# Two-branch gated linear attention block with adaptive modulation and RMS normalisation

A Trainium2 kernel in raw Bass, and a series of changes to it. Each change is traced through the code, then its result is given.

The kernel walks over blocks of 512 tokens, and each block streams 60 weight slots through the rings `w_raw`, `w_hi` and `w_lo`. The sync queue loads weights and tokens, the scalar engine makes the high part of each slot, the vector engine makes the low part, and the tensor engine forms each slot's product in three passes into the PSUM banks `A` and `F`. Small matmuls and transposes for the gates, states and outputs are placed between slots by `hosted`. The gpsimd engine writes constants and computes inverse roots for the normalisations. All order between engines comes from semaphores, most of whose targets `Signal.at(b, n)` computes from the block number and a count within the block.

## The inputs

The reference program's inputs, by name, type and shape:

~~~text
x: float32 [1, 4096, 1024]
c: float32 [1, 1024]
norm_w: float32 [1, 1024]
ada_w: float32 [1, 1024, 3072]
ada_b: float32 [1, 3072]
w_in: float32 [1, 1024, 5648]
gla_wa2: float32 [1, 16, 256]
gla_ba: float32 [1, 256]
gla_norm_w: float32 [1, 128]
hgrn_gamma: float32 [1, 512]
hgrn_norm_w: float32 [1, 128]
merge_b: float32 [1, 2048]
w_up_gla: float32 [1, 512, 1024]
w_up_hgrn: float32 [1, 512, 1024]
w_out: float32 [1, 1024, 1024]
final_norm_w: float32 [1024]
~~~

## The kernel

This version passes the check below. Parts that the changes do not touch are left out, as marked.

~~~python
import concourse.bass as bass
from concourse import mybir
from contextlib import ExitStack
P = 128
D = 1024
KT = D // P
T = 512
NT = T // P
CHUNK = 64
NC_BLK = T // CHUNK
LR = 16
GKW = 256
GW = GKW + LR
HEADS = 4
EPS = 1e-6
RAW, RING = 4, 3
SLOT_W = 4 * GW
F0, GK0, I0, GV0, GQ0, HQ0, GZ0, HZ0, MG0 = 0, 4, 6, 10, 14, 16, 20, 24, 28
MG_SLOT, UP_SLOT, _s = {}, {}, MG0
for _j in range(KT):
    for _g in range(2):
        MG_SLOT[_s] = (_j, _g)
# ... lines 23 to 29 left out
SLOTS = OUT0 + 8
UP_AT = {j: s for s, j in UP_SLOT.items()}
MG_AT = {v: s for s, v in MG_SLOT.items()}
STEP_AT = [GZ0 - 1 + i for i in range(8)]
XT_AT = [53, 54, 56, 57]
assert SLOTS == 60 and SLOTS % RAW == 0 and SLOTS % RING == 0
ACT_LINKS, DVE_LINKS = 14, 25
def slot_width(s):
    return SLOT_W if GK0 <= s < I0 else 1024
class Signal:
    def __init__(self, sem, per, head=0):
        self.sem, self.per, self.head = sem, per, head
    def at(self, b, n):
        return b * self.per + (self.head + n)
def build(nc, x, mod_in, cols, rows, w_stream, ada, out):
    fp32, f32r = mybir.dt.float32, mybir.dt.float32r
    ALU, ACT, AX = mybir.AluOpType, mybir.ActivationFunctionType, mybir.AxisListType
    NB = x.shape[0] // T
    ctx = ExitStack()
    with ctx:
        base = nc.sbuf_base
        top = [(base + 31) // 32 * 32]
        def sb(name, shape, dt, at=None):
            size = 4
            for n in shape[1:]:
                size *= n
            if at is None:
                at = top[0]
                top[0] = (at + size + 31) // 32 * 32
            return nc.alloc_sbuf_tensor_at(name, shape, dt, offset=at)
        def here():
            return top[0]
        def sem(name):
            return ctx.enter_context(nc.semaphore(name))
        def signal(name, per, head=0):
            return Signal(sem(name), per, head)
# ... lines 66 to 89 left out
        q_h = sb("q_h", [P, HEADS, T], fp32)
        xn = sb("xn", [P, 2, D], fp32, at=q_at)
        q_g = sb("q_g", [P, 2, T], fp32)
        oraw_at = here()
        o_tm = sb("o_tm", [P, NT, 2 * 512], fp32)
        xy = sb("xy", [P, NT, D], fp32, at=oraw_at)
        S_h = sb("S_h", [P, 2, HEADS, P], fp32)
        S_g = sb("S_g", [P, 2, 2, 2, P], fp32)
        a_cols = sb("a_cols", [P, 6, NC_BLK], fp32)
        gates_at = here()
        gates = sb("gates", [P, 2, 2, T], fp32)
        lrT = sb("lrT", [LR, T], fp32, at=gates_at)
        h_tmp_at = here()
        h_tmp = sb("h_tmp", [P, KT, P], fp32)
        a_rows = sb("a_rows", [NC_BLK, 768], fp32, at=h_tmp_at)
        row_bc = sb("row_bc", [P, 4, 512], fp32)
        c1, c2, c3 = row_bc[:, 0, :], row_bc[:, 1, :], row_bc[:, 2, :]
        ba_bc = row_bc[:, 3, 0:GKW]
        gate_bc = sb("gate_bc", [P, D], fp32)
        fnw_bc = sb("fnw_bc", [P, D], fp32)
        ident = sb("ident", [P, P], fp32)
        tri = sb("tri", [P, 2, P], fp32)
        ind = sb("ind", [P, 2, NT, NC_BLK], fp32)
        wa2 = sb("wa2", [LR, GKW], fp32)
        n_cols = cols.shape[1]
        col = sb("col", [P, n_cols], fp32)
        cT, norm_w, merge_b, nw = col[:, 0:8], col[:, 8:16], col[:, 16:32], col[:, 32:34]
        a_col = sb("a_col", [P, KT], fp32)
        s_col = sb("s_col", [P, 2 * KT], fp32)
        small = sb("small", [P, 8], fp32)
        c_act = sb("c_act", [P, KT], fp32)
        mhalf = sb("mhalf", [P, 16], fp32)
        ssq = sb("ssq", [P, 2, 16], fp32)
        rstd = sb("rstd", [P, 2, 16], fp32)
        x_ss = sb("x_ss", [P, NT], fp32)
        x_rs = sb("x_rs", [P, NT], fp32)
        y_ss = sb("y_ss", [P, NT], fp32)
        y_rs = sb("y_rs", [P, NT], fp32)
        assert top[0] <= nc.sbuf_usable_end, (top[0], nc.sbuf_usable_end)
        def bank(name):
            return ctx.enter_context(nc.psum_tensor(name, [P, 512], fp32))
        A = [bank(f"A{i}") for i in range(4)]
        F = [bank(f"F{i}") for i in range(2)]
        R = [bank(f"R{i}") for i in range(2)]
        raw_in = [signal(f"raw_in{r}", SLOTS // RAW * 16) for r in range(RAW)]
        w_hi_done = signal("w_hi_done", SLOTS)
        w_split = signal("w_split", SLOTS)
        slot_done = signal("slot_done", SLOTS)
        a_done = signal("a_done", 24)
        f_copied = signal("f_copied", 4)
        gk_copied = signal("gk_copied", 4)
# ... lines 141 to 163 left out
        kdec_g_ready = signal("kdec_g_ready", 1)
        gend_done, a_rows_ready = signal("gend_done", 1), signal("a_rows_ready", 2)
        aT_done, a_ready = signal("aT_done", 1), signal("a_ready", 1)
        dS_done, S_ready = signal("dS_done", 8), signal("S_ready", 8)
        o_done, o_copied = signal("o_done", 8), signal("o_copied", 8)
        o_sq, ssq_done = signal("o_sq", 8), signal("ssq_done", 8)
        rstd_ready = signal("rstd_ready", 2)
        og_ready = signal("og_ready", 2)
# ... lines 172 to 190 left out
        def wait_tile(eng, b, group, t, s):
            if t < 3:
                eng.wait_ge(a_done.sem, a_done.at(b, 3 * group + t + 1))
            else:
                eng.wait_ge(slot_done.sem, slot_done.at(b, s + 1))
        block = ctx.enter_context(nc.Block())
        @block.sync
        def _(sp):
            def load_w(s):
                r = s % RAW
                sp.dma_start(w_raw[:, r, 0:slot_width(s)],
                             w_stream[s, :, 0:slot_width(s)]).then_inc(raw_in[r].sem, 16)
            def load_x(nb, t):
                sp.dma_start(xn[:, t % 2, :],
                             x[bass.ds(nb * T + t * P, P), :]).then_inc(xn_in[t % 2].sem, 16)
# ... lines 206 to 228 left out
            def body(b, last):
                for s in range(SLOTS):
                    if not (last and s + RAW >= SLOTS):
                        sp.wait_ge(w_split.sem, w_split.at(b, s + 1))
                        load_w((s + RAW) % SLOTS)
                    if s == 38:
                        sp.wait_ge(slot_done.sem, slot_done.at(b, UP_AT[0] + 1))
                        sp.dma_start(xy[:, :, :], x[bass.ds(b * T, T), :]
                                     .rearrange("(t p) d -> p t d", p=P)).then_inc(xy_in.sem, 16)
                    if s in (39, 40) and not last:
                        load_x(b + 1, s - 39)
                    if s in (57, 58) and not last:
                        sp.wait_ge(xT_done.sem, xT_done.at(b + 1, s - 56))
                        load_x(b + 1, s - 55)
                for t in range(NT):
                    sp.wait_ge(y_ready.sem, y_ready.at(b, t + 1))
                    sp.dma_start(out[bass.ds(b * T + t * P, P), :], xy[:, t, :]).then_inc(out_stored.sem, 16)
            with sp.Fori(0, NB - 1) as b:
                body(b, False)
            body(NB - 1, True)
            sp.wait_ge(out_stored.sem, out_stored.at(NB, 0))
        @block.gpsimd
        def _(pool):
            links = [0]
            def link(ins):
                links[0] += 1
                ins.then_inc(pool_link, 1)
                pool.wait_ge(pool_link, links[0])
            link(nc.gpsimd.memset(ident[:, :], 0.0))
            link(nc.gpsimd.affine_select(out=ident[:, :], in_=ident[:, :], compare_op=ALU.not_equal, fill=1.0,
                                         base=0, pattern=[[-1, P]], channel_multiplier=1))
            for v, val in ((0, 1.0), (1, 1.0 / 16.0)):
                link(nc.gpsimd.memset(tri[:, v, :], val))
                link(nc.gpsimd.affine_select(out=tri[:, v, :], in_=tri[:, v, :], compare_op=ALU.is_gt, fill=0.0,
                                             base=0, pattern=[[-1, P]], channel_multiplier=1))
                link(nc.gpsimd.memset(tri[CHUNK:P, v, 0:CHUNK], 0.0))
                link(nc.gpsimd.memset(ind[:, v, :, :], 0.0))
                for t in range(NT):
                    for c in range(2):
                        link(nc.gpsimd.memset(ind[c * CHUNK:(c + 1) * CHUNK, v, t, 2 * t + c:2 * t + c + 1], val))
            link(nc.gpsimd.memset(mhalf[:, :], -0.5))
            link(nc.gpsimd.memset(S_h[:, :, :, :], 0.0))
            nc.gpsimd.memset(S_g[:, :, :, :, :], 0.0).then_inc(consts, 1)
            pw = [0]
            def inverse_root(dst, src, n, ready):
                k = dst.shape[1]
                nc.gpsimd.tensor_scalar(dst, src, 1.0 / n, EPS, ALU.mult, ALU.add).then_inc(pool_pow, 1)
                pw[0] += 1
                pool.wait_ge(pool_pow, pow_base(pw[0]))
                nc.gpsimd.tensor_tensor(dst, dst, mhalf[:, 0:k], ALU.pow).then_inc(ready.sem, 1)
            pow_base = lambda n: n
            def x_tile(nb, t):
                pool.wait_ge(x_sq.sem, x_sq.at(nb, t + 1))
                inverse_root(x_rs[:, t:t + 1], x_ss[:, t:t + 1], D, x_rstd)
            for t in range(NT):
                x_tile(0, t)
            head = pw[0]
            PER = 2 + 2 * NT
            def body(b, last):
                nonlocal pow_base
                pw[0] = 0
                pow_base = lambda n: b * PER + (head + n)
                for fam in range(2):
                    pool.wait_ge(ssq_done.sem, ssq_done.at(b, 4 * fam + 4))
                    inverse_root(rstd[:, fam, :], ssq[:, fam, :], P, rstd_ready)
                if not last:
                    for t in range(NT):
                        x_tile(b + 1, t)
                for t in range(NT):
                    pool.wait_ge(y_sq.sem, y_sq.at(b, t + 1))
                    inverse_root(y_rs[:, t:t + 1], y_ss[:, t:t + 1], D, y_rstd)
            with pool.Fori(0, NB - 1) as b:
                body(b, False)
            body(NB - 1, True)
        @block.scalar
        def _(act):
            AF = nc.scalar.activation
            link_at = [None, 0, 0]
            def link(ins):
                link_at[1] += 1
                ins.then_inc(act_link, 1)
                act.wait_ge(act_link, link_at[0] * ACT_LINKS + (link_at[2] + link_at[1])
                            if link_at[0] is not None else link_at[1])
            def split_hi(b, s):
                act.wait_ge(raw_in[s % RAW].sem, raw_in[s % RAW].at(b, (s // RAW + 1) * 16))
                n = slot_width(s)
                AF(w_hi[:, s % RING, 0:n], w_raw[:, s % RAW, 0:n], ACT.Copy).then_inc(w_hi_done.sem, 1)
            def x_square(nb, t):
                act.wait_ge(xn_in[t % 2].sem, xn_in[t % 2].at(nb, (t // 2 + 1) * 16))
                link(AF(gates[:, 0, :, :].rearrange("p a n -> p (a n)"), xn[:, t % 2, :], ACT.Square,
                        accum_out=x_ss[:, t:t + 1]))
                nc.scalar.activation(small[:, 0:1], x_ss[:, t:t + 1], ACT.Copy).then_inc(x_sq.sem, 1)
            def h_high(nb, t):
                act.wait_ge(h_affine.sem, h_affine.at(nb, t + 1))
                AF(h_hi[:, :, t * P:(t + 1) * P], h_tmp[:, :, :], ACT.Copy).then_inc(h_hi_done.sem, 1)
            act.wait_ge(const_in, 96)
            link(AF(c_act[:, :], cT, ACT.Sigmoid))
            nc.scalar.activation(small[:, 0:1], c_act[:, 0:1], ACT.Copy).then_inc(act_pre, 1)
            for t in (0, 1):
                x_square(0, t)
            act.wait_ge(dve_pre, 1)
            link(AF(c1, c1, ACT.Ln))
            AF(c2, c3, ACT.Ln).then_inc(act_pre, 1)
            for s in range(RING):
                split_hi(0, s)
            for t in range(NT):
                if t >= 2:
                    x_square(0, t)
                h_high(0, t)
            link_at[2] = link_at[1]
            def softplus_abs(buf, signals):
                link(AF(buf, buf, ACT.Abs))
                link(AF(buf, buf, ACT.Exp, scale=-1.0))
                AF(buf, buf, ACT.Ln, bias=1.0).then_inc(signals.sem, 1)
            flat = lambda t: t[:, :, :].rearrange("p t n -> p (t n)")
            def body(b, last):
                link_at[0], link_at[1] = b, 0
                for s in range(SLOTS):
# ... lines 347 to 370 left out
                    if GQ0 <= s < HQ0:
                        n = s - GQ0
                        AF(q_g[:, n, :], F[n % 2][:, :], ACT.Copy, scale=0.125).then_inc(gq_used.sem, 1)
                    if HQ0 <= s < GZ0:
                        n = s - HQ0
                        if n >= 2:
                            act.wait_ge(hq_used.sem, hq_used.at(b, n - 1))
                        AF(gates[:, 0, n % 2, :], F[n % 2][:, :], ACT.Sigmoid).then_inc(hq_sig.sem, 1)
                    if s in MG_SLOT:
                        j, g = MG_SLOT[s]
# ... lines 381 to 386 left out
                    if s in UP_SLOT:
                        j = UP_SLOT[s]
                        act.wait_ge(up_used.sem, up_used.at(b, j + 1))
                        AF(m_hi[:, j, :], gates[:, j % 2, 0, :], ACT.Copy).then_inc(m_hi_done.sem, 1)
                    if s == 4:
                        act.wait_ge(f_copied.sem, f_copied.at(b, 4))
                        link(AF(flat(t1), flat(z_f), ACT.Abs))
                    if s == 5:
                        link(AF(flat(t1), flat(t1), ACT.Exp, scale=-1.0))
                        AF(flat(t1), flat(t1), ACT.Ln, bias=1.0).then_inc(f_act.sem, 1)
                    if s == 9:
                        act.wait_ge(f_dve.sem, f_dve.at(b, 1))
                        link(AF(flat(t1), flat(t1), ACT.Abs))
                    if s == 10:
                        link(AF(flat(t1), flat(t1), ACT.Exp, scale=-1.0))
                        AF(flat(t1), flat(t1), ACT.Ln, bias=1.0).then_inc(f_act.sem, 1)
                    if s == 7:
                        act.wait_ge(lrT_done.sem, lrT_done.at(b, 1))
                        AF(lrT[:, :], R[0][0:LR, :], ACT.Copy).then_inc(lrT_copied.sem, 1)
                    if s == 11:
                        act.wait_ge(y_added.sem, y_added.at(b, 1))
                        link(AF(flat(t3), flat(y_g), ACT.Abs))
                        link(AF(flat(t3), flat(t3), ACT.Exp, scale=-1.0))
                        AF(flat(t3), flat(t3), ACT.Ln, bias=1.0).then_inc(g_act.sem, 1)
                    if s == 14:
# ... lines 412 to 415 left out
                    if s == 15:
                        act.wait_ge(grev_h_used.sem, grev_h_used.at(b, 4))
                        AF(flat(pk), flat(pk), ACT.Exp).then_inc(kexp_h.sem, 1)
                        act.wait_ge(gend_done.sem, gend_done.at(b, 1))
                        AF(a_rows[:, 0:512], R[0][0:NC_BLK, :], ACT.Exp).then_inc(a_rows_ready.sem, 1)
                        AF(a_rows[:, 512:768], R[1][0:NC_BLK, 0:GKW], ACT.Exp).then_inc(a_rows_ready.sem, 1)
                    for i in range(8):
                        if s == STEP_AT[i] + 1:
                            fam, t = divmod(i, 4)
                            if i == 0:
                                act.wait_ge(out_stored.sem, out_stored.at(b, 0))
                            act.wait_ge(o_done.sem, o_done.at(b, i + 1))
                            AF(o_tm[:, t, fam * 512:(fam + 1) * 512], (F[0] if i < 7 else R[0])[:, :],
                               ACT.Copy).then_inc(o_copied.sem, 1)
                            act.wait_ge(o_copied.sem, o_copied.at(b, i + 1))
                            if i:
                                act.wait_ge(ssq_done.sem, ssq_done.at(b, i))
                            AF(h_tmp[:, 0:4, :].rearrange("p a n -> p (a n)"),
                               o_tm[:, t, fam * 512:(fam + 1) * 512], ACT.Square).then_inc(o_sq.sem, 1)
                    for i in range(8):
                        if s == (29, 29, 29, 29, 30, 30, 31, 31)[i]:
                            fam, t = divmod(i, 4)
                            act.wait_ge(oT_done.sem, oT_done.at(b, i + 1))
                            src = A[t] if fam == 0 else R[t % 2]
                            AF(o_hi[:, 4 * fam:4 * fam + 4, t * P:(t + 1) * P],
                               src[:, :].rearrange("p (a n) -> p a n", a=4), ACT.Copy,
                               scale=nw[:, fam:fam + 1]).then_inc(o_hi_done.sem, 1)
                    if not last:
                        if s == 52:
                            act.wait_ge(m_split.sem, m_split.at(b, 8))
                            x_square(b + 1, 0)
                            act.wait_ge(x_sq.sem, x_sq.at(b + 1, 1))
                            x_square(b + 1, 1)
                        if s == 54:
                            h_high(b + 1, 0)
                        if s == 55:
                            act.wait_ge(x_sq.sem, x_sq.at(b + 1, 2))
                            x_square(b + 1, 2)
                            h_high(b + 1, 1)
                        if s == 56:
                            act.wait_ge(x_sq.sem, x_sq.at(b + 1, 3))
                            x_square(b + 1, 3)
                        if s == 57:
                            h_high(b + 1, 2)
                        if s == 58:
                            h_high(b + 1, 3)
                    if s == 59:
                        for t in range(NT):
                            act.wait_ge(y_sum.sem, y_sum.at(b, t + 1))
                            link(AF(gates[:, 1, :, :].rearrange("p a n -> p (a n)"), xy[:, t, :], ACT.Square,
                                    accum_out=y_ss[:, t:t + 1]))
                            nc.scalar.activation(small[:, 1:2], y_ss[:, t:t + 1], ACT.Copy).then_inc(y_sq.sem, 1)
                assert last or link_at[1] == ACT_LINKS, f"ACT_LINKS {link_at[1]}"
            with act.Fori(0, NB - 1) as b:
                body(b, False)
            body(NB - 1, True)
        @block.vector
        def _(dve):
            V = nc.vector
            link_at = [None, 0, 0]
            def link(ins):
                link_at[1] += 1
                ins.then_inc(dve_link, 1)
                dve.wait_ge(dve_link, link_at[0] * DVE_LINKS + (link_at[2] + link_at[1])
                            if link_at[0] is not None else link_at[1])
            def split_lo(b, s):
                dve.wait_ge(w_hi_done.sem, w_hi_done.at(b, s + 1))
                n = slot_width(s)
                V.tensor_tensor(w_lo[:, s % RING, 0:n], w_raw[:, s % RAW, 0:n],
                                w_hi[:, s % RING, 0:n].bitcast(fp32), ALU.subtract).then_inc(w_split.sem, 1)
            def x_norm(nb, t):
                dve.wait_ge(x_rstd.sem, x_rstd.at(nb, t + 1))
                V.tensor_scalar(xn[:, t % 2, :], xn[:, t % 2, :], x_rs[:, t:t + 1], None,
                                ALU.mult).then_inc(x_normed.sem, 1)
            def h_mod(nb, t):
                dve.wait_ge(xT_done.sem, xT_done.at(nb, t + 1))
                for k in range(KT):
                    last = V.tensor_scalar(h_tmp[:, k, :], R[k // 4][:, (k % 4) * P:(k % 4 + 1) * P],
                                           a_col[:, k:k + 1], s_col[:, k:k + 1], ALU.mult, ALU.add)
                last.then_inc(h_affine.sem, 1)
            def h_low(nb, t):
                dve.wait_ge(h_hi_done.sem, h_hi_done.at(nb, t + 1))
                V.tensor_tensor(h_lo[:, :, t * P:(t + 1) * P], h_tmp[:, :, :],
                                h_hi[:, :, t * P:(t + 1) * P].bitcast(fp32), ALU.subtract).then_inc(h_split.sem, 1)
                dve.wait_ge(h_split.sem, h_split.at(nb, t + 1))
            link(V.memset(small[:, 4:5], 0.0))
            dve.wait_ge(const_in, 96)
            dve.wait_ge(act_pre, 1)
            V.tensor_tensor(c_act[:, :], c_act[:, :], cT, ALU.mult).then_inc(c_ready, 1)
            link(V.tensor_tensor(c2, c1, c1, ALU.subtract))
            link(V.tensor_scalar(c2, c2, 1.0, None, ALU.add))
            link(V.reciprocal(c3, c2))
            link(V.tensor_tensor(c2, c2, c3, ALU.mult))
            link(V.tensor_tensor(c1, c2, c2, ALU.subtract))
            link(V.tensor_scalar(c1, c1, 0.0, 1.0 - 1e-6, ALU.max, ALU.min))
            link(V.tensor_scalar(c3, c1, -1.0, 1.0, ALU.mult, ALU.add))
            V.tensor_scalar(c1, c1, 1e-30, float(2 ** 50), ALU.max, ALU.mult).then_inc(dve_pre, 1)
            for t in (0, 1):
                x_norm(0, t)
            dve.wait_ge(act_pre, 2)
            link(V.tensor_scalar(c1, c1, -34.657359027997264, None, ALU.add))
            for n in range(6):
                dve.wait_ge(ada_pe, n + 1)
                V.tensor_tensor(mod_bc[:, n * 512:(n + 1) * 512], A[n % 4][:, :],
                                ada_b[:, n * 512:(n + 1) * 512], ALU.add).then_inc(ada_dve, 1)
            dve.wait_ge(ada_dve, 6)
            V.tensor_copy(gate_bc[:, :], mod_bc[:, 2 * D:3 * D])
# ... lines 523 to 526 left out
            link(V.tensor_scalar(a_col[:, :], s_col[:, KT:2 * KT], 1.0, None, ALU.add))
            V.tensor_tensor(a_col[:, :], a_col[:, :], norm_w, ALU.mult).then_inc(mod_ready, 1)
            dve.wait_ge(mod_ready, 1)
            for s in range(RING):
# ... lines 531 to 540 left out
            def over_tiles(row, n):
                return row.unsqueeze(1).broadcast_to([P, NT, n])
            def body(b, last):
                link_at[0], link_at[1] = b, 0
                for s in range(SLOTS):
                    if s in (GZ0 + 3, HZ0 + 3):
                        fam = (s - GZ0) // 4
                        for t in range(NT):
                            dve.wait_ge(z_sig.sem, z_sig.at(b, 4 * fam + t + 1))
                            V.tensor_tensor(v_g[:, t, :], A[t][:, :], v_g[:, t, :],
                                            ALU.mult).then_inc(z_used.sem, 1)
                    if s in (OUT0 + 3, OUT0 + 7):
                        n = (s - OUT0) // 4
                        if n == 0:
                            dve.wait_ge(xy_in.sem, xy_in.at(b, 16))
                        for t in range(NT):
                            wait_tile(dve, b, 6 + n, t, s)
                            cols_ = slice(n * 512, (n + 1) * 512)
                            y_tmp = q_g[:, t % 2, :]
                            V.tensor_tensor(y_tmp, A[t][:, :], gate_bc[:, cols_], ALU.mult).then_inc(out_used.sem, 1)
                            dve.wait_ge(out_used.sem, out_used.at(b, 4 * n + t + 1))
                            ins = V.tensor_tensor(xy[:, t, cols_], xy[:, t, cols_], y_tmp, ALU.add)
# ... lines 563 to 567 left out
                    if HQ0 <= s < GZ0:
                        n = s - HQ0
                        dve.wait_ge(hq_sig.sem, hq_sig.at(b, n + 1))
                        V.scalar_tensor_tensor(out=q_h[:, n, :], in0=F[n % 2][:, :], scalar=float(P) ** -0.5,
                                               in1=gates[:, 0, n % 2, :], op0=ALU.mult,
                                               op1=ALU.mult).then_inc(hq_used.sem, 1)
                    if s in UP_SLOT:
                        j = UP_SLOT[s]
# ... lines 576 to 581 left out
                        V.tensor_tensor(gates[:, j % 2, 0, :], gates[:, j % 2, 0, :], gates[:, j % 2, 1, :],
                                        ALU.add).then_inc(up_used.sem, 1)
                    if not (last and s + RING >= SLOTS):
                        split_lo(b if s + RING < SLOTS else b + 1, (s + RING) % SLOTS)
# ... lines 586 to 601 left out
                    if s == 11:
                        dve.wait_ge(f_act.sem, f_act.at(b, 2))
                        V.tensor_tensor(z_f[:, :, :], z_f[:, :, :], t1[:, :, :],
                                        ALU.add).then_inc(log_f_ready.sem, 1)
                    if s == 9:
                        dve.wait_ge(y_done.sem, y_done.at(b, 1))
# ... lines 608 to 621 left out
                    if s == 15:
                        dve.wait_ge(kexp_g.sem, kexp_g.at(b, 2))
                        V.tensor_tensor(gklr[:, :, 0:GKW], gklr[:, :, 0:GKW], t3[:, :, :],
                                        ALU.mult).then_inc(kdec_g_ready.sem, 1)
                    if s == 16:
                        dve.wait_ge(kexp_h.sem, kexp_h.at(b, 1))
                        V.tensor_tensor(kdec_h[:, :, :], pk[:, :, :], over_tiles(c3, 512),
                                        ALU.mult).then_inc(kdec_h_ready.sem, 1)
                    if s == 18:
                        dve.wait_ge(aT_done.sem, aT_done.at(b, 1))
# ... lines 632 to 634 left out
                    for i in range(8):
# ... lines 636 to 659 left out
                        if s == STEP_AT[i] + 2:
                            fam, t = divmod(i, 4)
                            dve.wait_ge(o_sq.sem, o_sq.at(b, i + 1))
                            V.tensor_reduce(out=ssq[:, fam, 4 * t:4 * t + 4], in_=h_tmp[:, 0:4, :],
                                            axis=AX.X, op=ALU.add).then_inc(ssq_done.sem, 1)
                    for fam, at in ((0, GZ0 + 3), (1, HZ0 + 3)):
                        if s == at + 1:
                            dve.wait_ge(z_used.sem, z_used.at(b, 4 * fam + 4))
                            dve.wait_ge(rstd_ready.sem, rstd_ready.at(b, fam + 1))
                            o_fam = o_tm[:, :, fam * 512:(fam + 1) * 512]
                            for t in range(NT):
# ... lines 671 to 674 left out
                            link(ins)
                            V.tensor_tensor(o_fam, o_fam, v_g[:, :, :], ALU.mult).then_inc(og_ready.sem, 1)
                    for i in range(8):
                        if s == (29, 29, 29, 29, 30, 30, 31, 31)[i]:
# ... lines 679 to 681 left out
                            for hh in range(1):
                                dst = o_hi[:, 4 * fam:4 * fam + 4, t * P:(t + 1) * P]
                                V.scalar_tensor_tensor(
                                    out=o_lo[:, 4 * fam:4 * fam + 4, t * P:(t + 1) * P],
                                    in0=src[:, :].rearrange("p (a n) -> p a n", a=4),
                                    scalar=nw[:, fam:fam + 1], in1=dst.bitcast(fp32),
                                    op0=ALU.mult, op1=ALU.subtract).then_inc(o_split.sem, 1)
                    if not last:
                        if s == 52:
# ... lines 691 to 707 left out
                    if s == 59:
                        for t in range(NT):
                            dve.wait_ge(y_rstd.sem, y_rstd.at(b, t + 1))
                            V.scalar_tensor_tensor(out=xy[:, t, :], in0=xy[:, t, :], scalar=y_rs[:, t:t + 1],
                                                   in1=fnw_bc[:, :], op0=ALU.mult,
                                                   op1=ALU.mult).then_inc(y_ready.sem, 1)
                assert last or link_at[1] == DVE_LINKS, f"DVE_LINKS {link_at[1]}"
            with dve.Fori(0, NB - 1) as b:
# ... lines 716 to 718 left out
        def _(pe):
            mm, tr = nc.tensor.matmul, nc.tensor.transpose
            def x_transpose(nb, t):
                pe.wait_ge(x_normed.sem, x_normed.at(nb, t + 1))
                if t:
                    pe.wait_ge(h_affine.sem, h_affine.at(nb, t))
                for k in range(KT):
                    last = tr(R[k // 4][:, (k % 4) * P:(k % 4 + 1) * P], xn[:, t % 2, k * P:(k + 1) * P],
                              ident[:, :])
                last.then_inc(xT_done.sem, 1)
# ... lines 729 to 739 left out
            for k in range(2 * KT):
                dst = (A[0], A[1], F[0], F[1])[k // 4]
                last = tr(dst[:, (k % 4) * P:(k % 4 + 1) * P], mod_bc[:, k * P:(k + 1) * P], ident[:, :])
            last.then_inc(modT, 1)
            pe.wait_ge(mod_ready, 1)
            for t in range(NT):
                x_transpose(0, t)
            PASSES = ((0, 0), (0, 1), (1, 0))
            h_, w_, o_, m_ = (h_hi, h_lo), (w_hi, w_lo), (o_hi, o_lo), (m_hi, m_lo)
            def token_major(b, s, part, parts, k_per, width, src, free, free_n, group):
                for t in range(NT):
                    if part == 0:
                        pe.wait_ge(free.sem, free.at(b, free_n + t))
                    for kk in range(k_per):
                        k = part * k_per + kk
                        for n, (ia, iw) in enumerate(PASSES):
                            last = mm(A[t][:, 0:width], src[ia][:, k, t * P:(t + 1) * P],
                                      w_[iw][:, s % RING, kk * width:(kk + 1) * width],
                                      start=(k == 0 and n == 0), stop=(k == KT - 1 and n == 2))
                    if t == NT - 1:
                        last.then_inc(slot_done.sem, 1)
                    elif part == parts - 1:
                        last.then_inc(a_done.sem, 1)
            def feature_major(b, s, dst):
                for k in range(KT):
                    for n, (iw, ia) in enumerate(PASSES):
                        last = mm(dst[:, :], w_[iw][:, s % RING, k * P:(k + 1) * P], h_[ia][:, k, :],
                                  start=(k == 0 and n == 0), stop=(k == KT - 1 and n == 2))
                last.then_inc(slot_done.sem, 1)
            def slot(b, s):
                pe.wait_ge(w_split.sem, w_split.at(b, s + 1))
                if s < GK0:
                    token_major(b, s, s - F0, 4, 2, 512, h_, out_used, -3, 0)
                elif s < I0:
                    token_major(b, s, s - GK0, 2, 4, GW, h_, f_copied, 1, 1)
                elif s < GV0:
                    token_major(b, s, s - I0, 4, 2, 512, h_, gk_copied, 1, 2)
                elif s < GQ0:
                    token_major(b, s, s - GV0, 4, 2, 512, h_, i_copied, 1, 3)
                elif s < HQ0:
                    n = s - GQ0
                    pe.wait_ge(mg_used.sem, mg_used.at(b, n - 1))
                    feature_major(b, s, F[n])
                elif s < GZ0:
                    n = s - HQ0
                    if n < 2:
                        pe.wait_ge(gq_used.sem, gq_used.at(b, n + 1))
                    else:
                        pe.wait_ge(hq_used.sem, hq_used.at(b, n - 1))
                    feature_major(b, s, F[n % 2])
                elif s < HZ0:
                    token_major(b, s, s - GZ0, 4, 2, 512, h_, gv_copied, 1, 4)
                elif s < MG0:
                    token_major(b, s, s - HZ0, 4, 2, 512, h_, z_used, 1, 5)
                elif s in MG_SLOT:
                    j, g = MG_SLOT[s]
                    if j == 0:
                        pe.wait_ge(o_copied.sem, o_copied.at(b, 7))
                    else:
                        pe.wait_ge(mg_used.sem, mg_used.at(b, 2 * j + g - 1))
                    feature_major(b, s, F[g])
                elif s in UP_SLOT:
                    j = UP_SLOT[s]
                    if j == 0:
                        pe.wait_ge(o_split.sem, o_split.at(b, 8))
                    elif j >= 2:
                        pe.wait_ge(up_used.sem, up_used.at(b, j - 1))
                    for g in range(2):
                        for k in range(HEADS):
                            for n, (iw, ia) in enumerate(PASSES):
                                kk = 4 * g + k
                                last = mm(A[2 * (j % 2) + g][:, :], w_[iw][:, s % RING, kk * P:(kk + 1) * P],
                                          o_[ia][:, kk, :], start=(k == 0 and n == 0),
                                          stop=(k == HEADS - 1 and n == 2))
                    last.then_inc(slot_done.sem, 1)
                else:
                    n, part = divmod(s - OUT0, 4)
                    if n == 0 and part == 0:
                        pe.wait_ge(m_split.sem, m_split.at(b, KT))
                        token_major(b, s, part, 4, 2, 512, m_, up_used, KT - 3, 6)
                    else:
                        token_major(b, s, part, 4, 2, 512, m_, out_used, 1, 7)
# ... lines 822 to 858 left out
            def o_transpose(b, i):
# ... lines 860 to 868 left out
                for g in range(4):
                    last = tr((A[t] if fam == 0 else R[t % 2])[:, g * P:(g + 1) * P],
                              o_tm[:, t, fam * 512 + g * P:fam * 512 + (g + 1) * P], ident[:, :])
                last.then_inc(oT_done.sem, 1)
            def hosted(b, s, last_block):
# ... lines 874 to 890 left out
                            pe.wait_ge(grev_h_used.sem, grev_h_used.at(b, t - 1))
                        mm(R[t % 2][:, :], tri[:, 0, :], z_f[:, t, :], start=True,
                           stop=True).then_inc(grev_h_done.sem, 1)
                if s == 14:
                    pe.wait_ge(grev_h_used.sem, grev_h_used.at(b, 4))
                    pe.wait_ge(log_a_ready.sem, log_a_ready.at(b, 1))
                    for t in range(NT):
                        last = mm(R[t // 2][:, (t % 2) * GKW:(t % 2 + 1) * GKW], tri[:, 1, :], y_g[:, t, :],
                                  start=True, stop=True)
                    last.then_inc(grev_g_done.sem, 1)
                if s == 15:
                    pe.wait_ge(kexp_g.sem, kexp_g.at(b, 2))
                    for t in range(NT):
                        mm(R[0][0:NC_BLK, :], ind[:, 0, t, :], z_f[:, t, :], start=(t == 0), stop=(t == NT - 1))
                    for t in range(NT):
                        last = mm(R[1][0:NC_BLK, 0:GKW], ind[:, 1, t, :], y_g[:, t, :], start=(t == 0),
                                  stop=(t == NT - 1))
                    last.then_inc(gend_done.sem, 1)
                if s == 17:
                    pe.wait_ge(a_rows_ready.sem, a_rows_ready.at(b, 2))
                    for i in range(6):
                        last = tr(R[0][:, i * NC_BLK:(i + 1) * NC_BLK], a_rows[:, i * P:(i + 1) * P],
                                  ident[0:NC_BLK, 0:NC_BLK])
                    last.then_inc(aT_done.sem, 1)
                for i in range(8):
                    if s == STEP_AT[i] + 1:
                        outputs(b, i)
                    if s == STEP_AT[i]:
                        pass
                for i in range(8):
                    if s == STEP_AT[i]:
                        increments(b, i)
                if s == 28:
                    for i in range(4):
                        o_transpose(b, i)
                if s in (29, 30):
                    for i in (4, 5) if s == 29 else (6, 7):
                        o_transpose(b, i)
                if not last_block and s in XT_AT:
                    x_transpose(b + 1, XT_AT.index(s))
            def body(b, last):
                for s in range(SLOTS):
                    if s == 0:
                        pe.wait_ge(h_split.sem, h_split.at(b, NT))
                    slot(b, s)
                    hosted(b, s, last)
# ... lines 937 to 949 left out
    def put(s, m):
        k = m.shape[0] // P
        stream[s, :, 0:k * m.shape[1]] = m.reshape(k, P, -1).transpose(1, 0, 2).reshape(P, -1)
# ... lines 953 to 967 left out
    def as_cols(v):
        return v.reshape(-1, P).T
# ... lines 970 to 975 left out
def kernel(**inputs):
# ... lines 977 to 982 left out
    for name, a in layout(np, inp).items():
        a = np.ascontiguousarray(a)
        arrays[f"in_{name}"] = a
        aps[name] = nc.dram_tensor(f"in_{name}", a.shape, mybir.dt.from_np(a.dtype), kind="ExternalInput").ap()
    out = nc.dram_tensor("result", list(aps["x"].shape), mybir.dt.float32, kind="ExternalOutput").ap()
# ... lines 988 to 991 left out
~~~

## The check

Each version is built for the chip and then run in the instruction-level simulator with its race detector on. The run must end, and the outputs must be finite and agree with the reference within bounds. A version can fail by a data race (a PSUM bank conflict among them), a semaphore race, a deadlock, NaN or inf, wrong values, a read of memory that it has not written, or a refusal by the build. The simulator fills memory that was never written with NaN and refuses most reads of bytes that still belong to an earlier tile.

## Change 1, to the kernel above

~~~diff
--- before.py
+++ after.py
@@ -119,6 +119,7 @@
         small = sb("small", [P, 8], fp32)
         c_act = sb("c_act", [P, KT], fp32)
         mhalf = sb("mhalf", [P, 16], fp32)
+        eps_t = sb("eps_t", [P, 16], fp32)
         ssq = sb("ssq", [P, 2, 16], fp32)
         rstd = sb("rstd", [P, 2, 16], fp32)
         x_ss = sb("x_ss", [P, NT], fp32)
@@ -267,19 +268,20 @@
                     for c in range(2):
                         link(nc.gpsimd.memset(ind[c * CHUNK:(c + 1) * CHUNK, v, t, 2 * t + c:2 * t + c + 1], val))
             link(nc.gpsimd.memset(mhalf[:, :], -0.5))
+            link(nc.gpsimd.memset(eps_t[:, :], EPS))
             link(nc.gpsimd.memset(S_h[:, :, :, :], 0.0))
             nc.gpsimd.memset(S_g[:, :, :, :, :], 0.0).then_inc(consts, 1)
             pw = [0]
-            def inverse_root(dst, src, n, ready):
+            def inverse_root(dst, src, ready):
                 k = dst.shape[1]
-                nc.gpsimd.tensor_scalar(dst, src, 1.0 / n, EPS, ALU.mult, ALU.add).then_inc(pool_pow, 1)
+                nc.gpsimd.tensor_tensor(dst, src, eps_t[:, 0:k], ALU.add).then_inc(pool_pow, 1)
                 pw[0] += 1
                 pool.wait_ge(pool_pow, pow_base(pw[0]))
                 nc.gpsimd.tensor_tensor(dst, dst, mhalf[:, 0:k], ALU.pow).then_inc(ready.sem, 1)
             pow_base = lambda n: n
             def x_tile(nb, t):
                 pool.wait_ge(x_sq.sem, x_sq.at(nb, t + 1))
-                inverse_root(x_rs[:, t:t + 1], x_ss[:, t:t + 1], D, x_rstd)
+                inverse_root(x_rs[:, t:t + 1], x_ss[:, t:t + 1], x_rstd)
             for t in range(NT):
                 x_tile(0, t)
             head = pw[0]
@@ -290,13 +292,13 @@
                 pow_base = lambda n: b * PER + (head + n)
                 for fam in range(2):
                     pool.wait_ge(ssq_done.sem, ssq_done.at(b, 4 * fam + 4))
-                    inverse_root(rstd[:, fam, :], ssq[:, fam, :], P, rstd_ready)
+                    inverse_root(rstd[:, fam, :], ssq[:, fam, :], rstd_ready)
                 if not last:
                     for t in range(NT):
                         x_tile(b + 1, t)
                 for t in range(NT):
                     pool.wait_ge(y_sq.sem, y_sq.at(b, t + 1))
-                    inverse_root(y_rs[:, t:t + 1], y_ss[:, t:t + 1], D, y_rstd)
+                    inverse_root(y_rs[:, t:t + 1], y_ss[:, t:t + 1], y_rstd)
             with pool.Fori(0, NB - 1) as b:
                 body(b, False)
             body(NB - 1, True)
@@ -315,7 +317,7 @@
                 AF(w_hi[:, s % RING, 0:n], w_raw[:, s % RAW, 0:n], ACT.Copy).then_inc(w_hi_done.sem, 1)
             def x_square(nb, t):
                 act.wait_ge(xn_in[t % 2].sem, xn_in[t % 2].at(nb, (t // 2 + 1) * 16))
-                link(AF(gates[:, 0, :, :].rearrange("p a n -> p (a n)"), xn[:, t % 2, :], ACT.Square,
+                link(AF(gates[:, 0, :, :].rearrange("p a n -> p (a n)"), xn[:, t % 2, :], ACT.Square, scale=D ** -0.5,
                         accum_out=x_ss[:, t:t + 1]))
                 nc.scalar.activation(small[:, 0:1], x_ss[:, t:t + 1], ACT.Copy).then_inc(x_sq.sem, 1)
             def h_high(nb, t):
@@ -431,7 +433,8 @@
                             if i:
                                 act.wait_ge(ssq_done.sem, ssq_done.at(b, i))
                             AF(h_tmp[:, 0:4, :].rearrange("p a n -> p (a n)"),
-                               o_tm[:, t, fam * 512:(fam + 1) * 512], ACT.Square).then_inc(o_sq.sem, 1)
+                               o_tm[:, t, fam * 512:(fam + 1) * 512], ACT.Square,
+                               scale=P ** -0.5).then_inc(o_sq.sem, 1)
                     for i in range(8):
                         if s == (29, 29, 29, 29, 30, 30, 31, 31)[i]:
                             fam, t = divmod(i, 4)
@@ -462,7 +465,7 @@
                     if s == 59:
                         for t in range(NT):
                             act.wait_ge(y_sum.sem, y_sum.at(b, t + 1))
-                            link(AF(gates[:, 1, :, :].rearrange("p a n -> p (a n)"), xy[:, t, :], ACT.Square,
+                            link(AF(gates[:, 1, :, :].rearrange("p a n -> p (a n)"), xy[:, t, :], ACT.Square, scale=D ** -0.5,
                                     accum_out=y_ss[:, t:t + 1]))
                             nc.scalar.activation(small[:, 1:2], y_ss[:, t:t + 1], ACT.Copy).then_inc(y_sq.sem, 1)
                 assert last or link_at[1] == ACT_LINKS, f"ACT_LINKS {link_at[1]}"
~~~

The change moves the division by n out of `inverse_root` and into the `scale` of the Square activations, and adds epsilon from a new buffer `eps_t` with `tensor_tensor`. Two things are to be checked: whether every sum that reaches `inverse_root` carries the factor 1/n exactly once, and whether `eps_t` fits in SBUF and is fully written before `inverse_root` first reads it.

The Trainium skill's page "ScalarE: Activation LUTs" gives an activation as `func(scale * in + bias)`, so `scale=D ** -0.5` turns each squared term into x²/1024 before `accum_out` sums it. `x_square` fills `x_ss` from 1024 elements, and slot 59 fills `y_ss` from 1024 elements. The `o_tm` Square, with `P ** -0.5`, writes x²/128 into `h_tmp`, and `tensor_reduce` sums its 128-wide axis into `ssq`. The three calls of `inverse_root` take `x_ss`, `ssq` and `y_ss`, and its new body multiplies by nothing. Each sum carries 1/n once.

`eps_t` takes 64 bytes per partition, and `sb` moves `top[0]` past it. The shared addresses `q_at`, `oraw_at`, `gates_at` and `h_tmp_at` are fixed earlier, and the assert on `nc.sbuf_usable_end` still bounds the total.

The memset covers all 128 partitions and 16 columns. It goes through `link`, so gpsimd waits on `pool_link` for its completion before it issues `x_tile(0, 0)`. Reads of `eps_t[:, 0:k]` use k of 1 or 16, all written.

Verdict: it passes the check.

Result: the version passed the check.

## Change 2, on top of change 1

~~~diff
--- before.py
+++ after.py
@@ -770,6 +770,8 @@
                                   start=(k == 0 and n == 0), stop=(k == KT - 1 and n == 2))
                 last.then_inc(slot_done.sem, 1)
             def slot(b, s):
+                if s == 18:
+                    pe.wait_ge(a_rows_ready.sem, a_rows_ready.at(b, 2))
                 pe.wait_ge(w_split.sem, w_split.at(b, s + 1))
                 if s < GK0:
                     token_major(b, s, s - F0, 4, 2, 512, h_, out_used, -3, 0)
@@ -909,8 +911,7 @@
                         last = mm(R[1][0:NC_BLK, 0:GKW], ind[:, 1, t, :], y_g[:, t, :], start=(t == 0),
                                   stop=(t == NT - 1))
                     last.then_inc(gend_done.sem, 1)
-                if s == 17:
-                    pe.wait_ge(a_rows_ready.sem, a_rows_ready.at(b, 2))
+                if s == 18:
                     for i in range(6):
                         last = tr(R[0][:, i * NC_BLK:(i + 1) * NC_BLK], a_rows[:, i * P:(i + 1) * P],
                                   ident[0:NC_BLK, 0:NC_BLK])
~~~

The change moves the `a_rows` transposes from `hosted` at slot 17 to slot 18 and puts their wait on `a_rows_ready` at the start of `slot` for slot 18. Two things are to be checked: whether `a_rows_ready` can reach its count without work that the tensor queue issues after that wait, and whether `R[0]` is read after `aT_done` before `increments` or `outputs` reuses it.

`a_rows_ready` counts 2 per block. Both increments come from the Exp activations of scalar slot 15, behind `gend_done`, whose matmuls the tensor queue issues in `hosted(b, 15)`. The new wait stands directly after `hosted(b, 17)`. The version it starts from waited at that same point, because no later printed branch of `hosted` fires at slot 17. Only the six transposes move, past slot 18's matmuls, so nothing behind the wait feeds it.

Slot 18 waits for `w_split.at(b, 19)` and `hq_used.at(b, 1)`, issued at vector slots 15 and 16, ahead of the vector wait on `aT_done` at slot 18. No circle forms.

Slots 18 and 19 write `F[0]` and `F[1]`. The first `increments` is hosted at `STEP_AT[0]` = 19 and the first `outputs` at 20, so both remain behind the transposes. The two waits that the transposes now follow belong to vector work ahead of `aT_done`, so they never ordered the read of `R[0]`. Every wait that can order that read before reuse still stands after the transposes.

Verdict: it passes the check.

Result: the version passed the check.

## Change 3, to the kernel above

~~~diff
--- before.py
+++ after.py
@@ -767,6 +767,8 @@
                                   start=(k == 0 and n == 0), stop=(k == KT - 1 and n == 2))
                 last.then_inc(slot_done.sem, 1)
             def slot(b, s):
+                if s == 18:
+                    pe.wait_ge(a_rows_ready.sem, a_rows_ready.at(b, 2))
                 pe.wait_ge(w_split.sem, w_split.at(b, s + 1))
                 if s < GK0:
                     token_major(b, s, s - F0, 4, 2, 512, h_, out_used, -3, 0)
@@ -906,8 +908,7 @@
                         last = mm(R[1][0:NC_BLK, 0:GKW], ind[:, 1, t, :], y_g[:, t, :], start=(t == 0),
                                   stop=(t == NT - 1))
                     last.then_inc(gend_done.sem, 1)
-                if s == 17:
-                    pe.wait_ge(a_rows_ready.sem, a_rows_ready.at(b, 2))
+                if s == 18:
                     for i in range(6):
                         last = tr(R[0][:, i * NC_BLK:(i + 1) * NC_BLK], a_rows[:, i * P:(i + 1) * P],
                                   ident[0:NC_BLK, 0:NC_BLK])
~~~

The change issues the `a_rows` transposes one slot later, in `hosted` at slot 18, with the `a_rows_ready` wait now ahead of that slot's matmuls. Two things are to be checked: whether `a_rows` and `R[0]` hold no other live data when the transposes run, and whether the vector engine's `aT_done` wait at slot 18 can be met without work that it issues later.

`a_rows` lies at `h_tmp_at`, and the scalar engine fills it at slot 15 from `R[0]` and `R[1]`, adding 2 to `a_rows_ready`. The tensor queue waits for both at the start of `slot(b, 18)`, so the sums in `R[0]` have been read before the transposes overwrite columns 0 to 47. Slot 18 writes only `F[0]`. The next printed write over `a_rows` is the Square into `h_tmp[:, 0:4, :]` at scalar slot 20, which waits for `o_done.at(b, 1)`. `outputs(b, 0)` is hosted at slot 20, behind the transposes, and the Trainium skill's page "TensorE: Matmul & The Clock Gate" states that matmuls complete in program order. The first `increments` is hosted at slot 19, and slot 18's waits on `w_split` and `hq_used`, which now precede the transposes, are met by vector work ahead of its `aT_done` wait, so they did not guard its read of `R[0]` before the change either. Neither buffer is overwritten too early.

Ahead of its `aT_done` wait at slot 18, the vector engine waits for `hq_sig.at(b, 3)`, the Sigmoid of slot 18's `F[0]`. It therefore already needed slot 18's matmuls. Those wait for `w_split.at(b, 19)` and `hq_used.at(b, 1)`, which come from vector slots 15 and 16. All of this precedes the `aT_done` wait, so the wait can be met.

Verdict: it passes the check.

Result: the version passed the check.

## Change 4, on top of change 2

~~~diff
--- before.py
+++ after.py
@@ -433,8 +433,7 @@
                             if i:
                                 act.wait_ge(ssq_done.sem, ssq_done.at(b, i))
                             AF(h_tmp[:, 0:4, :].rearrange("p a n -> p (a n)"),
-                               o_tm[:, t, fam * 512:(fam + 1) * 512], ACT.Square,
-                               scale=P ** -0.5).then_inc(o_sq.sem, 1)
+                               o_tm[:, t, fam * 512:(fam + 1) * 512], ACT.Square).then_inc(o_sq.sem, 1)
                     for i in range(8):
                         if s == (29, 29, 29, 29, 30, 30, 31, 31)[i]:
                             fam, t = divmod(i, 4)
~~~

The change drops `scale=P ** -0.5` from the Square activation that reads `o_tm` and writes `h_tmp`, and leaves the rest as it was. Two things are to be checked: whether `o_sq` and `ssq_done` still order each write of `h_tmp` against its reduction, and whether the sums in `ssq` have the scale that `inverse_root` expects when it forms `rstd`.

For each of the eight steps the scalar engine adds 1 to `o_sq` after its Square, and from step 1 on it first waits for `ssq_done.at(b, i)`. The vector engine waits for `o_sq.at(b, i + 1)`, reduces `h_tmp[:, 0:4, :]` and adds 1 to `ssq_done`. Dropping an operand touches none of these counts, so each reduction reads its own step's squares and the order holds.

The reduction sums 128 squares for each head. In the version it starts from, `inverse_root` has no factor 1/n: it adds `eps_t` and raises to the power -0.5. The Squares for `x_ss` and `y_ss` keep `scale=D ** -0.5`, but `ssq` now holds a sum where a mean is expected, 128 times too large. With epsilon at 1e-6, `rstd` comes out about 11.3 times too small.

The vector engine waits for `rstd_ready` before it forms `o_fam`, which feeds `o_hi` and the later products. Their result is added to the unscaled residual in `xy`, so the final normalisation by `y_rs` cannot cancel the factor, and `out` receives wrong values.

Verdict: it gives wrong values.

Result: the version gave wrong values.

~~~text
output 0 (1, 4096, 1024): relative error 5.089e-01 (under 2e-2 is asked for); farthest at (0, 2811, 625): 11.651651382446289 for 20.133304595947266
~~~
